# Gated merge of the two attention branches: alternating scratch tiles across DVE and ACT, and the ordering of the scaled FFN input tiles

A Trainium2 kernel in raw Bass, reviewed for correctness before it was run.

## The reference

~~~python
import math
import jax, jax.numpy as jnp
from jax import lax
import numpy as np
D_MODEL = 1024
BATCH = 1
SEQ = 1024
DEPTH = 1
DEC_BATCH = 1
DEC_SEQ = 64
PAST_LEN = 1024
CHUNK = 64
Q_BLOCK = 128
H_A = 8
DH_A = 64
H_B = 4
DH_B = 64
DV_B = 2 * DH_B
W_A = H_A * DH_A
W_B = H_B * DV_B
D_FF = 2816
CONV_W = 3
EPS = 1e-6
LAYER_IDX = 1
LAMBDA_INIT = 0.8 - 0.6 * math.exp(-0.3 * (LAYER_IDX - 1))
ALIBI_SLOPES = np.array([2.0 ** (-8.0 * (i + 1) / H_B) for i in range(H_B)], dtype=np.float32)
SPLIT_POINTS = [W_A, 2 * W_A, 3 * W_A, 3 * W_A + H_A,
                3 * W_A + H_A + W_B, 3 * W_A + H_A + 2 * W_B, 3 * W_A + H_A + 3 * W_B,
                3 * W_A + H_A + 3 * W_B + D_MODEL]
N_IN = 3 * W_A + H_A + 3 * W_B + 2 * D_MODEL
kernel_name = 'hybrid_fox_diff_convffn_stream_step'
def rms_norm(x, g):
    xf = x.astype(jnp.float32)
    y = xf * lax.rsqrt(jnp.mean(xf * xf, axis=-1, keepdims=True) + EPS)
    return (y * g.astype(jnp.float32)).astype(x.dtype)
def mixer_inputs(x, g_attn, w_in, b_f, qn_a, kn_a, qn_b, kn_b):
    B, T, _ = x.shape
    z = rms_norm(x, g_attn) @ w_in
    qa, ka, va, fa, qb, kb, vb, gate_a, gate_b = jnp.split(z, SPLIT_POINTS, axis=-1)
    qa = rms_norm(qa.reshape(B, T, H_A, DH_A), qn_a)
    ka = rms_norm(ka.reshape(B, T, H_A, DH_A), kn_a)
    va = va.reshape(B, T, H_A, DH_A)
    logf = jax.nn.log_sigmoid((fa + b_f).astype(jnp.float32))
    qb = rms_norm(qb.reshape(B, T, H_B, 2, DH_B), qn_b)
    kb = rms_norm(kb.reshape(B, T, H_B, 2, DH_B), kn_b)
    vb = vb.reshape(B, T, H_B, DV_B)
    return qa, ka, va, logf, qb, kb, vb, gate_a, gate_b
def fox_attend(q, cq, qpos, k, v, ck, kpos):
    s = jnp.einsum('bqhd,bshd->bhqs', q, k).astype(jnp.float32) * (DH_A ** -0.5)
    decay = jnp.swapaxes(cq, 1, 2)[..., :, None] - jnp.swapaxes(ck, 1, 2)[..., None, :]
    mask = kpos[None, :] <= qpos[:, None]
    s = jnp.where(mask, s + decay, -jnp.inf)
    p = jax.nn.softmax(s, axis=-1)
    return jnp.einsum('bhqs,bshd->bqhd', p.astype(v.dtype), v)
def diff_lambda(lq1, lk1, lq2, lk2):
    f32 = jnp.float32
    return (jnp.exp(jnp.sum(lq1.astype(f32) * lk1.astype(f32)))
            - jnp.exp(jnp.sum(lq2.astype(f32) * lk2.astype(f32))) + LAMBDA_INIT)
def diff_attend(q, qpos, k, v, kpos, lam):
    s = jnp.einsum('bqhmd,bshmd->bhmqs', q, k).astype(jnp.float32) * (DH_B ** -0.5)
    dist = jnp.abs(qpos[:, None] - kpos[None, :]).astype(jnp.float32)
    slopes = jnp.asarray(ALIBI_SLOPES)[:, None, None, None]
    mask = (kpos // CHUNK)[None, :] <= (qpos // CHUNK)[:, None]
    s = jnp.where(mask, s - slopes * dist, -jnp.inf)
    p = jax.nn.softmax(s, axis=-1)
    a = p[:, :, 0] - lam * p[:, :, 1]
    return jnp.einsum('bhqs,bshe->bqhe', a.astype(v.dtype), v)
def branch_merge(x, oa, ob, gate_a, gate_b, subln_b, w_oa, w_ob, w_out):
    B, T, _ = x.shape
    ob = rms_norm(ob, subln_b) * (1.0 - LAMBDA_INIT)
    ya = oa.reshape(B, T, W_A) @ w_oa
    yb = ob.reshape(B, T, W_B) @ w_ob
    m = jax.nn.sigmoid(gate_a) * ya + jax.nn.sigmoid(gate_b) * yb
    return x + m @ w_out
def conv_ffn(x, prev_u, g_ffn, w_up, conv_w, conv_b, w_down):
    T = x.shape[1]
    u = rms_norm(x, g_ffn) @ w_up
    up = jnp.concatenate([prev_u, u], axis=1)
    c = conv_w[0] * up[:, :T] + conv_w[1] * up[:, 1:T + 1] + conv_w[2] * up[:, 2:T + 2] + conv_b
    a, b = jnp.split(c, 2, axis=-1)
    out = (jax.nn.silu(a) * b) @ w_down
    return x + out, up[:, -(CONV_W - 1):]
def setup_inputs(seed: int = 0) -> dict:
    key = jax.random.key(seed)
    keys = jax.random.split(key, 28)
    def n(i, shape, scale):
        return scale * jax.random.normal(keys[i], shape, jnp.float32)
    return {
        'x_prompt': n(0, (BATCH, SEQ, D_MODEL), 1.0),
        'x_sample': n(1, (DEC_BATCH, DEC_SEQ, D_MODEL), 1.0),
        'cache_a_k': n(2, (DEC_BATCH, PAST_LEN, H_A, DH_A), 1.0),
        'cache_a_v': n(3, (DEC_BATCH, PAST_LEN, H_A, DH_A), 1.0),
        'cache_a_logf': jax.nn.log_sigmoid(2.0 + n(4, (DEC_BATCH, PAST_LEN, H_A), 1.0)),
        'cache_b_k': n(5, (DEC_BATCH, PAST_LEN, H_B, 2, DH_B), 1.0),
        'cache_b_v': n(6, (DEC_BATCH, PAST_LEN, H_B, DV_B), 1.0),
        'state_ffn_conv': n(7, (DEC_BATCH, CONV_W - 1, 2 * D_FF), 1.0),
        'g_attn': 1.0 + n(8, (D_MODEL,), 0.1),
        'w_in': n(9, (D_MODEL, N_IN), D_MODEL ** -0.5),
        'b_f': 2.0 + n(10, (H_A,), 0.5),
        'qn_a': 1.0 + n(11, (DH_A,), 0.1),
        'kn_a': 1.0 + n(12, (DH_A,), 0.1),
        'qn_b': 1.0 + n(13, (DH_B,), 0.1),
        'kn_b': 1.0 + n(14, (DH_B,), 0.1),
        'lambda_q1': n(15, (DH_B,), 0.1),
        'lambda_k1': n(16, (DH_B,), 0.1),
        'lambda_q2': n(17, (DH_B,), 0.1),
        'lambda_k2': n(18, (DH_B,), 0.1),
        'subln_b': 1.0 + n(19, (DV_B,), 0.1),
        'w_oa': n(20, (W_A, D_MODEL), W_A ** -0.5),
        'w_ob': n(21, (W_B, D_MODEL), W_B ** -0.5),
        'w_out': n(22, (D_MODEL, D_MODEL), D_MODEL ** -0.5),
        'g_ffn': 1.0 + n(23, (D_MODEL,), 0.1),
        'w_up': n(24, (D_MODEL, 2 * D_FF), D_MODEL ** -0.5),
        'conv_w': n(25, (CONV_W, 2 * D_FF), CONV_W ** -0.5),
        'conv_b': n(26, (2 * D_FF,), 0.01),
        'w_down': n(27, (D_FF, D_MODEL), D_FF ** -0.5),
    }
def reference(x_prompt, x_sample, cache_a_k, cache_a_v, cache_a_logf, cache_b_k, cache_b_v,
              state_ffn_conv, g_attn, w_in, b_f, qn_a, kn_a, qn_b, kn_b,
              lambda_q1, lambda_k1, lambda_q2, lambda_k2, subln_b, w_oa, w_ob, w_out,
              g_ffn, w_up, conv_w, conv_b, w_down):
    lam = diff_lambda(lambda_q1, lambda_k1, lambda_q2, lambda_k2)
    B, T, _ = x_prompt.shape
    qa, ka, va, logf, qb, kb, vb, ga, gb = mixer_inputs(x_prompt, g_attn, w_in, b_f, qn_a, kn_a, qn_b, kn_b)
    c = jnp.cumsum(logf, axis=1)
    pos = jnp.arange(T)
    nb = T // Q_BLOCK
    blk = lambda a: jnp.swapaxes(a.reshape((B, nb, Q_BLOCK) + a.shape[2:]), 0, 1)
    unblk = lambda a: jnp.swapaxes(a, 0, 1).reshape((B, T) + a.shape[3:])
    pos_blk = pos.reshape(nb, Q_BLOCK)
    oa = unblk(lax.map(lambda t: fox_attend(t[0], t[1], t[2], ka, va, c, pos), (blk(qa), blk(c), pos_blk)))
    ob = unblk(lax.map(lambda t: diff_attend(t[0], t[1], kb, vb, pos, lam), (blk(qb), pos_blk)))
    x1 = branch_merge(x_prompt, oa, ob, ga, gb, subln_b, w_oa, w_ob, w_out)
    y_prompt, p_conv = conv_ffn(x1, jnp.zeros((B, CONV_W - 1, 2 * D_FF), x1.dtype), g_ffn, w_up, conv_w, conv_b, w_down)
    Ts = x_sample.shape[1]
    P = cache_a_k.shape[1]
    qa_s, ka_s, va_s, logf_s, qb_s, kb_s, vb_s, ga_s, gb_s = mixer_inputs(x_sample, g_attn, w_in, b_f, qn_a, kn_a, qn_b, kn_b)
    qpos = P + jnp.arange(Ts)
    kpos = jnp.arange(P + Ts)
    ka_all = jnp.concatenate([cache_a_k.astype(ka_s.dtype), ka_s], axis=1)
    va_all = jnp.concatenate([cache_a_v.astype(va_s.dtype), va_s], axis=1)
    c_all = jnp.cumsum(jnp.concatenate([cache_a_logf.astype(jnp.float32), logf_s], axis=1), axis=1)
    kb_all = jnp.concatenate([cache_b_k.astype(kb_s.dtype), kb_s], axis=1)
    vb_all = jnp.concatenate([cache_b_v.astype(vb_s.dtype), vb_s], axis=1)
    oa_s = fox_attend(qa_s, c_all[:, P:], qpos, ka_all, va_all, c_all, kpos)
    ob_s = diff_attend(qb_s, qpos, kb_all, vb_all, kpos, lam)
    x1s = branch_merge(x_sample, oa_s, ob_s, ga_s, gb_s, subln_b, w_oa, w_ob, w_out)
    y_sample, s_conv = conv_ffn(x1s, state_ffn_conv.astype(x1s.dtype), g_ffn, w_up, conv_w, conv_b, w_down)
    return (y_prompt, y_sample,
            ka, va, logf.astype(x_prompt.dtype), kb, vb, p_conv,
            ka_s, va_s, logf_s.astype(x_sample.dtype), kb_s, vb_s, s_conv)
_drawn_inputs = setup_inputs
def setup_inputs(seed=0):
    import zlib
    import numpy as np
    out = dict(_drawn_inputs(seed))
    spreads = {}
    factors = {'cache_a_logf': 4.407, 'qn_a': 3.28, 'lambda_k2': 4.028, 'conv_b': 8.0}
    for name, (base, spread) in spreads.items():
        noise = np.random.default_rng([zlib.crc32(name.encode()), seed]).standard_normal(out[name].shape)
        drawn = base * np.exp(spread * noise) if base else spread * noise
        out[name] = __import__('jax').numpy.asarray(drawn.astype(out[name].dtype))
    for name, factor in factors.items():
        out[name] = (out[name] * factor).astype(out[name].dtype)
    return out
~~~

## The kernel before

This version failed with a data race:

~~~text
RaceCondition: Single-core race (core 0)
WRITE(mt0) without proper synchronization with prior op READ(mt0) which is DVE instruction #883, but this WRITE is only synchronized with DVE instructions through #882.
Prior Instruction I-10358 : DVE TensorScalarPtr out=[dt.float32r@m_l_set:R[DVE_tmp_10356][[8704, 128], [1, 364]]] in=[dt.float32@mt0_set:[[364, 128], [1, 364]], 0.5, dt.float32@m_h_set:R[DVE_tmp_10359][[8704, 128], [1, 364]]] op0=AluOpType.mult reverse0=False op1=AluOpType.subtract reverse1=False apply_transpose=False is_tensor_scalar_addr=False is_scalar_tensor_tensor=True is_tensor_tensor_scan=False negate_second_output=False  update:S[m_l]++1
Current Instruction I-10364 : DVE TensorScalarPtr wait:S[mg_f]>=R[DVE_tmp_10361] out=[dt.float32@mt0_set:[[364, 128], [1, 364]]] in=[dt.float32@gate0_set+364:[[1088, 128], [1, 364]], 1, dt.float32@psS_set+512:[[1536, 128], [1, 364]]] op0=AluOpType.add reverse0=False op1=AluOpType.mult reverse1=False apply_transpose=False is_tensor_scalar_addr=False is_scalar_tensor_tensor=True is_tensor_tensor_scan=False negate_second_output=False 
~~~

Parts that the change does not touch are left out, as marked.

~~~python
import math
from contextlib import ExitStack
import numpy as np
import concourse.bass as bass
from concourse import mybir
F32 = mybir.dt.float32
F32R = mybir.dt.float32r
I32 = mybir.dt.int32
ALU = mybir.AluOpType
ACT = mybir.ActivationFunctionType
AX = mybir.AxisListType.X
P = 128
D = 1024
T_P = 1024
T_S = 64
T = T_P + T_S
PAST = 1024
KB = D // P
DH = 64
H_A = 8
W_A = 512
W_B = 512
D_FF = 2816
FB = D_FF // P
EPS = 1e-6
LAMBDA_INIT = 0.8 - 0.6 * math.exp(-0.3 * (1 - 1))
BIG = 2.0 ** 100
NT = 9
CHUNKS = [(0, 364), (364, 364), (728, 360)]
Z_QA, Z_KA, Z_VA, Z_F = 0, W_A, 2 * W_A, 3 * W_A
Z_QB = 3 * W_A + H_A
Z_KB, Z_VB = Z_QB + W_B, Z_QB + 2 * W_B
Z_G = Z_QB + 3 * W_B
UNITS = 8
TILES = [7, 8, 6, 5, 4, 3, 2, 1, 0]
GROUPS = [6, 6, 5, 5]
PASSES = [(0, 0), (0, 1), (1, 0)]
PROLOGUE_PLAN = [("W", "F"), ("W", "Q"), "F0", "F1", "F2", ("FORGET",), ("W", "K"), "Q0", "Q1", "Q2", ("W", "V"),
                 "K0", "K1", "K2", "V0", "V1", "V2", "NQ0", "NQ1", "NQ2", "NK0", "NK1", "NK2", ("NORM",),
                 "VT0", "VT1", "VT2", "KT0", "KT1", "KT2", ("SPLIT",), "KC0", "KC1", ("WFIRST",)]
PROLOGUE_JOBS = [x for x in PROLOGUE_PLAN if isinstance(x, str)]
PROLOGUE_BLOCKS = {"F": (1, 1), "Q": (2, 0), "K": (3, 1), "V": (4, 0)}
# ... lines 43 to 91 left out
WEIGHTS_AFTER = {True: {"Q0": "K", "K0": "V", "V2": "G0", "G00": "G1"}, False: {"G00": "G1"}}
BLOCKS = {True: ["Q", "K", "V", "G0", "G1"], False: ["G0", "G1"]}
SLOT = {"Q": 0, "K": 1, "V": 0, "G0": 0, "G1": 1}
# ... lines 95 to 106 left out
def build(nc, ins, outs):
    ctx = ExitStack()
    sem = lambda n: ctx.enter_context(nc.semaphore(n))
# ... lines 110 to 120 left out
    x_scr = nc.dram_tensor("x_scr", (KB, P, T), F32).ap()
    gate_scr = nc.dram_tensor("gate_scr", (16, P, T), F32).ap()
    o_scr = nc.dram_tensor("o_scr", (UNITS, P, T), F32).ap()
    c_scr = nc.dram_tensor("c_scr", (2, H_A, T), F32).ap()
    def alloc(stack):
        return (lambda n, s, d=F32: stack.enter_context(nc.sbuf_tensor(n, s, d)),
                lambda n, s: stack.enter_context(nc.psum_tensor(n, s, F32)))
# ... lines 128 to 152 left out
    TGROUPS = [range(0, 3), range(3, 6), range(6, 9)]
# ... lines 154 to 166 left out
    x_tm = sb1("x_tm", [P, NT, D])
    xT = sb1("xT", [P, KB, T])
    sq1 = [sb1(f"sq1_{i}", [P, T]) for i in range(2)]
    rstd1 = sb1("rstd1", [P, T])
    rows = sb1("rows", [44, 8, P])
    all_ones = sb1("all_ones", [P, P])
    dist_i = sb1("dist_i", [P, T], I32)
    lamv = sb1("lamv", [P, 4, DH])
    lamt = sb1("lamt", [P, 2 * DH + 4])
    maskf = sb1("maskf", [P, P])
    clog_tm = sb1("clog_tm", [P, 8, H_A])
    clog = sb1("clog", [H_A, PAST])
    s1.close()
    s1b = ExitStack()
    sb1b, _ = alloc(s1b)
    fz = sb1b("fz", [H_A, T])
    fa = sb1b("fa", [H_A, T])
    fones = sb1b("fones", [H_A, T])
    logf = sb1b("logf", [H_A, T])
    csum = sb1b("csum", [H_A, 2, T])
    lf_tm = sb1b("lf_tm", [P, NT, H_A])
    s1b.close()
    s2 = ExitStack()
    sb2, _ = alloc(s2)
    qs = [sb2(f"q_{'hl'[h]}", [P, T], F32R) for h in range(2)]
    ks = [sb2(f"k_{'hl'[h]}", [P, T], F32R) for h in range(2)]
    v_hl = sb2("v_hl", [P, NT, 2, P], F32R)
    kcs = [sb2(f"kc_{'hl'[h]}", [P, PAST], F32R) for h in range(2)]
    vc_hl = sb2("vc_hl", [P, 8, 2, P], F32R)
    zq, zk, zv = (sb2(n, [P, T]) for n in ("zq", "zk", "zv"))
    sqq, sqk = (sb2(n, [P, T]) for n in ("sqq", "sqk"))
    v_tm = sb2("v_tm", [P, NT, P])
    k_tm = sb2("k_tm", [P, NT, P])
    o_tm = sb2("o_tm", [P, NT, P])
    junk = sb2("junk", [P, P])
    sc = [sb2(f"sc{m}", [P, T]) for m in range(2)]
    pt = [sb2(f"pT_{'hl'[h]}", [P, NT, P], F32R) for h in range(2)]
    cum_p = [sb2(f"cum_p{m}", [P, T_P]) for m in range(2)]
    cum_s = [sb2(f"cum_s{m}", [P, T]) for m in range(2)]
    vc_raw = sqk[:, 0:PAST].rearrange("p (t c) -> p t c", c=P)
    gate_st = [zv, sqq]
    oT_st = sqk
    s2.close()
    xact.close()
    s3 = ExitStack()
    sb3, _ = alloc(s3)
    wraw3 = [sb3(f"wraw3_{s}", [P, KB, P]) for s in range(2)]
    wsp3 = [[sb3(f"w3_{'hl'[h]}{s}", [P, KB, P], F32R) for h in range(2)] for s in range(2)]
    s3r = ExitStack()
    sb3r, _ = alloc(s3r)
    o_all = sb3r("o_all", [P, UNITS, T])
    s3r.close()
    s3m = ExitStack()
    sb3m, _ = alloc(s3m)
    ms = [sb3m(f"m_{'hl'[h]}", [P, KB, T], F32R) for h in range(2)]
    s3o = ExitStack()
    sb3o, _ = alloc(s3o)
    os_ = [sb3o(f"o_{'hl'[h]}", [P, KB, T], F32R) for h in range(2)]
    gates = [sb3o(f"gate{i}", [P, T]) for i in range(2)]
    mt = [sb3o(f"mt{i}", [P, 364]) for i in range(2)]
    s3o.close()
    s4 = ExitStack()
    sb4, _ = alloc(s4)
    x1 = sb4("x1", [P, KB, T])
    ones4 = sb4("ones4", [P, P])
    x_in = [sb4(f"x_in{i}", [P, T]) for i in range(2)]
    sq4 = [sb4(f"sq4_{i}", [P, T]) for i in range(2)]
    rstd4 = sb4("rstd4", [P, T])
    s4.close()
    s3m.close()
    s5 = ExitStack()
    sb5, _ = alloc(s5)
    x2s = [sb5(f"x2_{'hl'[h]}", [P, KB, T], F32R) for h in range(2)]
    sb5("x1_stays", [P, KB, T])
    gsp = [sb5(f"g_{'hl'[h]}", [P, max(GROUPS), T], F32R) for h in range(2)]
    TU = T + 4
    ub = [sb5(f"u{i}", [P, NT * P + 8]) for i in range(2)]
    edges = sb5("edges", [P, 4, 2 * FB])
    edge_rows = sb5("edge_rows", [4 * FB, 2, P])
    ct = [sb5(f"ct{i}", [P, TU - 2]) for i in range(2)]
    y_blk = [c[:, 0:T] for c in ct]
    y_tm = [u[:, 0:NT * P].rearrange("p (t c) -> p t c", c=P) for u in ub]
    s5.close()
    s3.close()
    names = ("ld_vec ld_x ld_xs ld_small ld_clog lf_out c_out x_out "
             "idt cst dst msk vecT vecD xT_f xT_e sq_d ms_f sqrt1 rstd_d xh_s xl_s xh_d pool1 "
             "fz_e fchain lf_d csum_d clT_f clT_e lfT_f lfT_e lam_v lam_a small_d vpad "
             "wraw_s wh_d wl_d pj_f pj_d kcl_d s_f s_d p_d rd_d ps_d cb_d t_f th_d tl_d av_f o_d om_d "
             "rs_d of_d sq_rt norm_d sph_d spl_d vch_d vcl_d dch st_v st_k st_g0 st_g1 st_o ld_vc ld_kc ld_cum "
             "w3_s0 w3_s1 w3h w3l ld_o0 ld_o1 oh_d ol_d mg_f mg_d ld_g gmul m_h m_l ld_xi0 ld_xi1 wo_f x1_d sq4_d "
             "ms4_f sqrt4 r4_d t4_s x2h x2l on4 up_f up_free u_free edge_d edge_o edgeT_f edgeT_e ct_a c1_d silu_d gm_d gh_d gl_free dn_f dn_free "
             "dst_a dst_m idr yT_f yT_free y_o0 y_o1 pads hold_dve hold_pool dchain").split()
    S = {n: sem(n) for n in names}
    def wait(e, name, value):
        if isinstance(value, int) and value <= 0:
            return
        e.wait_ge(S[name], value)
    def hold(e, name, value, own):
        if isinstance(value, int) and value <= 0:
            return
        e.wait_ge(S[name], value)
        e.sem_inc(S[own], 1)
    PLANS = {(k, n): unit_plan(k, n) for k, n in (("A", True), ("B", True), ("B", False))}
    INDEX = {kn: plan_index(p) for kn, p in PLANS.items()}
    JOBS1 = PROLOGUE_JOBS
    J_PRO, J_UNIT = len(JOBS1), len(INDEX["A", True][0])
    assert J_PRO % 2 == 0 and J_UNIT % 2 == 0 and J_UNIT == len(INDEX["B", True][0])
    J1 = {n: i + 1 for i, n in enumerate(JOBS1)}
    class Unit:
        def __init__(self, u, kind, nxt):
            self.u, self.kind, self.nxt = u, kind, nxt
            self.plan = PLANS[kind, nxt]
            self.job, self.s, self.grp = INDEX[kind, nxt]
            self.next_kind = None if not nxt else ("B" if kind == "B" or (isinstance(u, int) and u == 3) else "A")
            self.j0 = u * J_UNIT + J_PRO
            self.w0 = u * 5 + 4
            self.s0 = u * 18
            self.g0 = u * 18 if kind == "A" else u * 9 + 36
        def block(self, name):
# ... lines 286 to 295 left out
    def _(sp):
        sp.dma_start(x_tm[:, 0:8, :], x_p.rearrange("o (t p) d -> (o p) t d", p=P)).then_inc(S["ld_x"], 16)
        sp.dma_start(x_tm[0:T_S, 8, :], x_s[0]).then_inc(S["ld_xs"], 16)
        def load_w(dst, b, src):
            wait(sp, "wl_d", b - 1)
            sp.dma_start(dst, src).then_inc(S["wraw_s"], 16)
        for n, c in enumerate([Z_F, Z_QA, Z_KA, Z_VA]):
# ... lines 303 to 319 left out
        units(sp, body)
        wait(sp, "pj_f", J_PRO + 7 * J_UNIT + INDEX["B", False][0]["G12"])
        oa = w_oa.rearrange("(k p) (i s c) -> i s p k c", p=P, c=P, s=2)
        ob = w_ob.rearrange("(k p) (i s c) -> i s p k c", p=P, c=P, s=2)
# ... lines 324 to 352 left out
    def _(pool):
# ... lines 354 to 449 left out
        for fb in range(KB):
            wait(pool, "gmul", 3 * fb)
            for g in range(2):
                pool.dma_start(gates[g][:], gate_scr[g * KB + fb]).then_inc(S["ld_g"], 16)
        pool.wait_ge(S["mg_f"], 3 * KB)
        pool.wait_ge(S["gmul"], 3 * KB)
# ... lines 456 to 475 left out
    def _(pe):
# ... lines 477 to 503 left out
        for k in range(KB):
# ... lines 505 to 507 left out
            for part, (t0, t1, out) in enumerate(((0, 4, psT[:, 0:512]), (4, 8, psT[:, 512:1024]), (8, 9, psO[:, 0:T_S]))):
                wait(pe, "xT_e", 3 * (k - 1) + part + 1)
                for t in range(t0, t1):
                    if t < 8:
# ... lines 512 to 528 left out
        def job(name, n, idx, base_of, U=None):
            bank = banks[(idx - 1) % 2]
            wait(pe, "pj_d", n - 2)
            kind, c = name[:-1], int(name[-1])
            if kind in ("F", "Q", "K", "V", "G0", "G1"):
# ... lines 534 to 579 left out
        def body(U):
            u = U.u
            for it in U.plan:
# ... lines 583 to 585 left out
                elif it[0] == "S":
                    i, m = it[1:]
                    s = U.s[i, m]
                    wait(pe, "s_d", U.s0 + (s - 1))
                    if s == 1:
                        pe.wait_ge(S["spl_d"], u * 3 + 3)
# ... lines 592 to 611 left out
                elif it[0] == "T":
# ... lines 613 to 616 left out
                    else:
                        pe.wait_ge(S["cb_d"], U.grp[i, m] + (U.u * 9 - 36))
                    wait(pe, "tl_d", g - 1)
                    src = sc[m]
                    if i == 8:
                        wait(pe, "o_d", g - 1)
                    for kb in range(8 if i == 8 else i + 1):
                        r = pe.transpose(psT[:, P * kb:P * kb + P], src[:, P * kb:P * kb + P], ident[:])
# ... lines 625 to 627 left out
                elif it[0] == "AV":
                    i, m = it[1:]
                    g = U.g0 + U.grp[i, m]
                    pe.wait_ge(S["tl_d"], g)
                    wait(pe, "o_d", g - 1)
                    vc = slice(DH * m, DH * m + DH) if U.kind == "A" else slice(0, P)
                    w = vc.stop - vc.start
# ... lines 635 to 670 left out
        for fb in range(KB):
            pe.wait_ge(S["w3l"], KB + fb + 1)
            for c, (c0, m) in enumerate(CHUNKS):
                j = 3 * fb + c
                wait(pe, "x1_d", j - 1)
                split_product(banks[j % 2][:, 0:m], wsp3[fb % 2], ms, range(KB), slice(c0, c0 + m)).then_inc(S["wo_f"], 1)
            if fb >= 1:
                sums4(fb - 1)
        sums4(KB - 1)
        pe.wait_ge(S["x2l"], KB)
        pe.wait_ge(S["sqrt4"], 3)
        blk, f0 = 2 * KB, 0
# ... lines 683 to 724 left out
    def _(act):
# ... lines 726 to 763 left out
        def evacuate(name, n, idx, base_of, U=None):
# ... lines 765 to 775 left out
            elif kind in ("Q", "K"):
                z, q = (zq, sqq) if kind == "Q" else (zk, sqk)
                if c == 0:
# ... lines 779 to 781 left out
                    else:
                        act.wait_ge(S["spl_d"], U.u * 3 + 3)
                        if kind == "Q":
                            wait(act, "st_g1", U.u * 16)
                        else:
                            act.wait_ge(S["vcl_d"], U.u + 1)
                copy(z[:, tok], src)
                r = act.activation(q[:, tok], src, ACT.Square)
            elif kind == "V":
                if c == 0 and U is not None:
                    wait(act, "st_g0", U.u * 16)
                r = copy(zv[:, tok], src)
            elif kind in ("NQ", "NK"):
# ... lines 795 to 811 left out
            elif kind in ("G0", "G1"):
                g = int(kind[1])
                if c == 0 and not U.nxt:
                    act.wait_ge(S[f"st_g{g}"], U.u * 16)
                r = act.activation(gate_st[g][:, tok], src, ACT.Tanh, scale=0.5)
            elif kind == "OT":
                if c == 0:
                    act.wait_ge(S["vcl_d"], U.u + 1)
                kw = {} if U.kind == "A" else {"scale": sub_g}
                whole = (3 if c < 2 else 2) * P
                r = copy(oT_st[:, 3 * P * c:3 * P * c + whole], bank[:, 0:whole], **kw)
# ... lines 823 to 844 left out
        for it in PROLOGUE_PLAN:
# ... lines 846 to 851 left out
            elif it[0] == "FORGET":
                act.wait_ge(S["pj_d"], J1["F2"])
                act.activation(fa[:], fz[:], ACT.Abs).then_inc(S["fz_e"], 1)
                act.wait_ge(S["fz_e"], 1)
                act.activation(fa[:], fa[:], ACT.Exp, scale=-1.0).then_inc(S["fz_e"], 1)
                act.wait_ge(S["fz_e"], 2)
                act.activation(fa[:], fa[:], ACT.Ln, bias=one_t[0:H_A]).then_inc(S["fz_e"], 1)
# ... lines 859 to 867 left out
        def body(U):
            u = U.u
            for it in U.plan:
# ... lines 871 to 873 left out
                elif it[0] == "VC":
                    act.wait_ge(S["ld_vc"], u * 16 + 16)
                    wait(act, "av_f", U.g0)
                    copy(vc_hl[:, :, 0, :], vc_raw).then_inc(S["vch_d"], 1)
                elif it[0] == "S":
                    i, m = it[1:]
                    n = keys_of(i)
                    act.wait_ge(S["s_d"], U.s0 + U.s[i, m])
                    act.activation(sc[m][:, 0:n], sc[m][:, 0:n], ACT.Exp, bias=smin[:, m:m + 1], scale=-1.0,
                                   accum_out=den[:, m:m + 1]).then_inc(S["p_d"], 1)
                elif it[0] == "C":
                    i, n = it[1], keys_of(it[1])
                    c = U.grp[i, 0]
                    act.wait_ge(S["rd_d"], 72 + c + (u * 9 - 36))
                    copy(sc[1][:, 0:n], sc[1][:, 0:n], scale=rden[:, 1:2]).then_inc(S["ps_d"], 1)
                elif it[0] == "T":
                    i, m = it[1:]
                    g = U.g0 + U.grp[i, m]
                    act.wait_ge(S["t_f"], g)
                    wait(act, "av_f", g - 1)
                    nb = 8 if i == 8 else i + 1
                    r = copy(pt[0][:, 0:nb, :], psT[:, 0:P * nb].rearrange("p (t c) -> p t c", c=P))
                    if i == 8:
                        r = copy(pt[0][0:T_S, 8, :], psO[0:T_S, 256:384])
                    r.then_inc(S["th_d"], 1)
                elif it[0] == "AV":
                    i, m = it[1:]
                    g = U.g0 + U.grp[i, m]
                    act.wait_ge(S["o_d"], g)
                    if U.kind == "A":
                        act.wait_ge(S["rd_d"], g)
                        part = o_tm[:, i, DH * m:DH * m + DH]
                        copy(part, part, scale=rden[:, m:m + 1]).then_inc(S["om_d"], 1)
                    else:
                        act.activation(junk[:], o_tm[:, i, :], ACT.Square, accum_out=sumsq[:, i:i + 1]
                                       ).then_inc(S["om_d"], 1)
                elif it[0] == "W":
                    name = it[1]
                    before = {"K": U.j0, "V": U.j0 + U.job.get("Q2", 0), "G0": U.j0 + U.job.get("V2", 0),
                              "G1": U.j0 + U.job.get("K2", 0)}[name]
                    w_high(SLOT[name], U.block(name), "pj_f", before)
                elif it[0] == "WFIRST":
                    w_high(0, U.w0 + 6, "pj_f", U.j0 + U.job["G02"])
                elif it[0] == "NORM":
                    norm_roots(U)
                elif it[0] == "SPLIT":
                    split_qkv(U)
                elif it[0] == "OFIN" and U.kind == "B":
                    act.wait_ge(S["om_d"], U.g0 + 9)
                    act.activation(rsub, sumsq, ACT.Sqrt, bias=eps_t, scale=1.0 / P).then_inc(S["rs_d"], 1)
        units(act, body)
        def w3_high(s, loaded, sem_name, value):
            act.wait_ge(S[f"w3_s{s}"], loaded)
            wait(act, sem_name, value)
            copy(wsp3[s][0][:], wraw3[s][:]).then_inc(S["w3h"], 1)
        last = J_PRO + 7 * J_UNIT
        w3_high(0, 32, "pj_f", last + INDEX["B", False][0]["G12"])
        w3_high(1, 32, "pj_f", last)
        act.wait_ge(S["st_o"], 128)
        act.wait_ge(S["st_v"], 256)
        act.wait_ge(S["st_k"], 256)
        act.wait_ge(S["av_f"], 108)
        act.wait_ge(S["o_d"], 108)
        act.wait_ge(S["of_d"], 4)
        for k in range(UNITS):
            act.wait_ge(S["ld_o0" if k < 7 else "ld_o1"], 16)
            copy(os_[0][:, k, :], o_all[:, k, :]).then_inc(S["oh_d"], 1)
        def merge(i):
            for s in range(2):
                for c, (c0, m) in enumerate(CHUNKS):
                    j = i * 6 + (3 * s + c)
                    act.wait_ge(S["mg_d"], j + 1)
                    if isinstance(i, int) and j == 0:
                        act.wait_ge(S["ol_d"], UNITS)
                    copy(ms[0][:, i * 2 + s, c0:c0 + m], mt[0][:, 0:m], scale=0.5).then_inc(S["m_h"], 1)
                w3_high(s, (i * 32 + 64) if (isinstance(i, int) and i < 3) or not isinstance(i, int) else 144,
                        "mg_f", i * 6 + (3 * s + 3))
        merge(0)
        with act.Fori(1, 3) as i:
            merge(i)
        merge(3)
        for fb in range(KB):
            act.wait_ge(S["x1_d"], 3 * fb + 3)
            wait(act, "ms4_f", fb - 1)
            act.activation(sq4[fb % 2][:], x1[:, fb, :], ACT.Square).then_inc(S["sq4_d"], 1)
            w3_high(fb % 2, 128 + 16 * (fb // 2 + 2), "wo_f", 3 * fb + 3)
        act.wait_ge(S["ms4_f"], KB)
        for c, (c0, n) in enumerate(CHUNKS):
            act.activation(rstd4[:, c0:c0 + n], three[c], ACT.Sqrt, bias=eps_t).then_inc(S["sqrt4"], 1)
        for k in range(KB):
            act.wait_ge(S["t4_s"], k + 1)
            copy(x2s[0][:, k, :], sq4[k % 2][:]).then_inc(S["x2h"], 1)
        act.sem_inc(S["up_free"], 6)
        act.sem_inc(S["yT_free"], 3)
        act.wait_ge(S["x2l"], KB)
        act.wait_ge(S["pads"], 4)
        pair, f0 = 8, 0
        state = cstate.rearrange("p (r b) -> p b r", r=2)
        for gi, ng in enumerate(GROUPS):
            if gi:
                act.wait_ge(S["dn_f"], 24 * gi)
            with act.Fori(0, ng) as i:
                done = i * 6 + 6 * f0
                for h in range(2):
                    act.wait_ge(S["u_free"], i * 2 + (2 * f0 + h + 1))
                    copy(ub[h][:, T_P + 2:T_P + 4], state[:, i + (f0 + FB * h), :])
                    for c, (c0, m) in enumerate(CHUNKS):
                        x = 3 * h + c
                        act.wait_ge(S["up_f"], i * 6 + (6 * f0 + x + 1))
                        src = ring_u[x]
                        if c < 2:
                            r = copy(ub[h][:, c0 + 2:c0 + 2 + m], src[:, 0:m])
                        else:
                            copy(ub[h][:, c0 + 2:T_P + 2], src[:, 0:T_P - c0])
                            r = copy(ub[h][:, T_P + 4:TU], src[:, T_P - c0:m])
                        r.then_inc(S["up_free"], 1)
                    act.wait_ge(S[f"w3_s{h}"], i * 16 + (64 + 16 * (pair + 2)))
                    copy(wsp3[h][0][:], wraw3[h][:]).then_inc(S["w3h"], 1)
                    if h == 1:
                        act.wait_ge(S["u_free"], i * 2 + (2 * f0 + 3))
                        act.activation(ct[0][:], ct[0][:], ACT.Silu).then_inc(S["silu_d"], 1)
                    act.wait_ge(S["up_free"], i * 6 + (6 * f0 + 3 * h + 9))
                    act.wait_ge(S["gl_free"], i + (f0 + 1))
                    b = i + (f0 + FB * h)
                    act.activation(ct[h][:], ub[h][:, 2:TU], ACT.Identity, scale=taps[2][:, bass.ds(b, 1)],
                                   bias=cbias[:, bass.ds(b, 1)]).then_inc(S["ct_a"], 1)
                act.wait_ge(S["gm_d"], i + (f0 + 1))
                copy(gsp[0][:, i, 0:T_P], ct[1][:, 0:T_P])
                copy(gsp[0][:, i, T_P:T], ct[1][:, T_P + 2:TU - 2]).then_inc(S["gh_d"], 1)
            pair += ng
            f0 += ng
            final = gi == len(GROUPS) - 1
            if final:
                for x in range(2):
                    act.wait_ge(S["edgeT_f"], x + 1)
                    copy(edge_rows[:, x, :], psT[0:4 * FB, 512 * x:512 * x + P]).then_inc(S["edgeT_e"], 1)
            def down(i):
                for s in range(2):
# ... lines 1012 to 1015 left out
                    if final:
                        wait(act, f"y_o{s}", i * 32)
                        for part in range(3):
                            act.wait_ge(S["yT_f"], i * 6 + (3 * s + part + 1))
# ... lines 1020 to 1036 left out
    def _(dve):
# ... lines 1038 to 1054 left out
        dve.tensor_reduce(out=lamt[:, 128:130], in_=lamt[:, 0:128].rearrange("p (a d) -> p a d", a=2),
                          axis=AX, op=ALU.add).then_inc(S["lam_v"], 1)
        dve.wait_ge(S["lam_a"], 1)
        link(dve.tensor_tensor(neg_lam, lamt[:, 131:132], lamt[:, 130:131], ALU.subtract))
        link(dve.tensor_scalar(neg_lam, neg_lam, -LAMBDA_INIT, None, ALU.add))
        dve.wait_ge(S["dst_a"], 1)
        dve.memset(dist[0:DH, T - DH:T], BIG).then_inc(S["dst_m"], 1)
        for k in range(KB):
            dve.wait_ge(S["xT_e"], 3 * k + 3)
            wait(dve, "ms_f", k - 1)
            dve.tensor_tensor(sq1[k % 2][:], xT[:, k, :], xT[:, k, :], ALU.mult).then_inc(S["sq_d"], 1)
        dve.wait_ge(S["sqrt1"], 3)
# ... lines 1067 to 1070 left out
        def x_scaled(k):
            wait(dve, "xh_s", k - 1)
            dve.scalar_tensor_tensor(sq1[k % 2][:], xT[:, k, :], gain_attn[:, k:k + 1], rstd1[:],
                                     ALU.mult, ALU.mult).then_inc(S["xh_d"], 1)
# ... lines 1075 to 1114 left out
        for it in PROLOGUE_PLAN:
# ... lines 1116 to 1118 left out
            elif it[0] == "FORGET":
# ... lines 1120 to 1126 left out
                dve.tensor_tensor_scan(csum[:, 0, 0:T_P], fones[:, 0:T_P], logf[:, 0:T_P], 0.0,
                                       ALU.mult, ALU.add).then_inc(S["csum_d"], 1)
                dve.tensor_tensor_scan(csum[:, 1, 0:PAST], fones[:, 0:PAST], clog[:], 0.0,
                                       ALU.mult, ALU.add).then_inc(S["csum_d"], 1)
                dve.wait_ge(S["csum_d"], 2)
                dve.tensor_tensor_scan(csum[:, 1, PAST:T], fones[:, PAST:T], logf[:, T_P:T],
                                       csum[:, 1, PAST - 1:PAST], ALU.mult, ALU.add).then_inc(S["csum_d"], 1)
            elif it[0] == "W" and it[1] in ("K", "V"):
                no, slot = PROLOGUE_BLOCKS[it[1]]
# ... lines 1136 to 1142 left out
        def body(U):
# ... lines 1144 to 1147 left out
            for it in order:
# ... lines 1149 to 1159 left out
                elif it[0] == "S":
# ... lines 1161 to 1168 left out
                    hold(dve, "s_f", U.s0 + U.s[i, m], "hold_dve")
                    dve.tensor_tensor_reduce(out=sc[m][:, 0:n], in0=psS[:, 0:n], in1=term, scale=1.0, scalar=3e38,
                                             op0=ALU.add, op1=ALU.min, accum_out=smin[:, m:m + 1]
                                             ).then_inc(S["s_d"], 1)
                elif it[0] == "C":
# ... lines 1174 to 1181 left out
                    dve.scalar_tensor_tensor(sc[0][:, 0:n], sc[0][:, 0:n], rden[:, 0:1], sc[1][:, 0:n],
                                             ALU.mult, ALU.add).then_inc(S["cb_d"], 1)
                elif it[0] == "T":
                    i, m = it[1:]
                    g = U.g0 + U.grp[i, m]
                    dve.wait_ge(S["th_d"], g)
                    nb = 8 if i == 8 else i + 1
                    r = rest(pt[1][:, 0:nb, :], psT[:, 0:P * nb].rearrange("p (t c) -> p t c", c=P), pt[0][:, 0:nb, :])
                    if i == 8:
                        r = rest(pt[1][0:T_S, 8, :], psO[0:T_S, 256:384], pt[0][0:T_S, 8, :])
                    r.then_inc(S["tl_d"], 1)
                    if U.kind == "A":
                        dve.reciprocal(rden[:, m:m + 1], den[:, m:m + 1]).then_inc(S["rd_d"], 1)
                elif it[0] == "AV":
                    i, m = it[1:]
                    g = U.g0 + U.grp[i, m]
                    dve.wait_ge(S["av_f"], g)
                    if U.grp[i, m] == 1 and (not isinstance(u, int) or u > 0):
                        dve.wait_ge(S["pj_f"], U.j0)
                    w = DH if U.kind == "A" else P
                    dve.tensor_reduce(out=o_tm[:, i, w * m:w * m + w], in_=psO[:, 0:2 * w].rearrange("p (a d) -> p d a", a=2),
                                      axis=AX, op=ALU.add).then_inc(S["o_d"], 1)
                elif it[0] == "W":
                    w_low(SLOT[it[1]], U.block(it[1]))
                elif it[0] == "WFIRST":
                    w_low(0, U.w0 + 6)
                elif it[0] == "NORM":
                    base = links + n_link
                    for x, (z, q) in enumerate(((zq, sqq), (zk, sqk))):
                        g_ = ((gq_a, gk_a) if U.next_kind == "A" else (gq_b, gk_b))[x]
                        dve.wait_ge(S["sq_rt"], (u + 1) * 2 + (1 + x))
                        dve.reciprocal(q[:], q[:]).then_inc(S["dch"], 1)
                        dve.wait_ge(S["dch"], base + (x + 1))
                        r = dve.scalar_tensor_tensor(z[:], z[:], g_, q[:], ALU.mult, ALU.mult)
                    n_link += 2
                    r.then_inc(S["norm_d"], 1)
                elif it[0] == "SPLIT":
                    split_qkv(U)
                elif it[0] == "OFIN" and U.kind == "B":
                    dve.wait_ge(S["rs_d"], u - 3)
                    dve.reciprocal(rsub, rsub).then_inc(S["dch"], 1)
                    n_link += 1
                    dve.wait_ge(S["dch"], links + n_link)
                    dve.tensor_tensor(o_tm[:], o_tm[:], rsub.rearrange("p (t a) -> p t a", a=1).broadcast_to([P, NT, P]),
                                      ALU.mult).then_inc(S["of_d"], 1)
            assert not U.nxt or n_link == (2 if U.kind == "A" else 13)
        units(dve, body)
        def w3_low(s, number):
            dve.wait_ge(S["w3h"], number)
            rest(wsp3[s][1][:], wraw3[s][:], wsp3[s][0][:]).then_inc(S["w3l"], 1)
        w3_low(0, 1)
        w3_low(1, 2)
        for k in range(UNITS):
            dve.wait_ge(S["oh_d"], k + 1)
            rest(os_[1][:, k, :], o_all[:, k, :], os_[0][:, k, :]).then_inc(S["ol_d"], 1)
        def merge(i):
            for s in range(2):
                for c, (c0, m) in enumerate(CHUNKS):
                    j, x = i * 6 + (3 * s + c), (3 * s + c) % 2
                    if c == 0:
                        dve.wait_ge(S["ld_g"], i * 64 + (32 * s + 32))
                    dve.wait_ge(S["mg_f"], j + 1)
                    for g, bank in ((0, psS), (1, psT)):
                        r = dve.scalar_tensor_tensor(mt[g][:, 0:m], gates[g][:, c0:c0 + m], 1.0,
                                                     bank[:, 512 * x:512 * x + m], ALU.add, ALU.mult)
                    r.then_inc(S["gmul"], 1)
                    dve.wait_ge(S["gmul"], j + 1)
                    dve.tensor_tensor(mt[0][:, 0:m], mt[0][:, 0:m], mt[1][:, 0:m], ALU.add).then_inc(S["mg_d"], 1)
                    dve.wait_ge(S["m_h"], j + 1)
                    dve.scalar_tensor_tensor(ms[1][:, i * 2 + s, c0:c0 + m], mt[0][:, 0:m], 0.5,
                                             high_of(ms[0][:, i * 2 + s, c0:c0 + m]), ALU.mult, ALU.subtract
                                             ).then_inc(S["m_l"], 1)
                w3_low(s, i * 2 + (s + 3))
        with dve.Fori(0, 4) as i:
            merge(i)
        for fb in range(KB):
            for c, (c0, m) in enumerate(CHUNKS):
                j = 3 * fb + c
                dve.wait_ge(S["wo_f"], j + 1)
                if c == 0:
                    dve.wait_ge(S[f"ld_xi{fb % 2}"], 16 * (fb // 2 + 1))
                dve.tensor_tensor(x1[:, fb, c0:c0 + m], banks[j % 2][:, 0:m], x_in[fb % 2][:, c0:c0 + m],
                                  ALU.add).then_inc(S["x1_d"], 1)
            w3_low(fb % 2, KB + 2 + fb + 1)
        dve.wait_ge(S["sqrt4"], 3)
        link(dve.reciprocal(rstd4[:], rstd4[:]))
        dve.wait_ge(S["x1_d"], 3 * KB)
        def x2_scaled(k):
            wait(dve, "x2h", k - 1)
            dve.scalar_tensor_tensor(sq4[k % 2][:], x1[:, k, :], gain_ffn[:, k:k + 1], rstd4[:],
                                     ALU.mult, ALU.mult).then_inc(S["t4_s"], 1)
        def x2_low(k):
            dve.wait_ge(S["x2h"], k + 1)
            rest(x2s[1][:, k, :], sq4[k % 2][:], x2s[0][:, k, :]).then_inc(S["x2l"], 1)
        x2_scaled(0)
        for k in range(1, KB):
            x2_scaled(k)
            x2_low(k - 1)
        x2_low(KB - 1)
        for h in range(2):
            dve.memset(ub[h][:, 0:2], 0.0).then_inc(S["pads"], 1)
            dve.memset(ct[h][:, 0:2], 0.0).then_inc(S["pads"], 1)
        dve.sem_inc(S["u_free"], 2)
        dve.sem_inc(S["gl_free"], 1)
        dve.sem_inc(S["dn_free"], 3)
        blk, f0 = 2 * KB, 0
        for gi, ng in enumerate(GROUPS):
            with dve.Fori(0, ng) as i:
                for h in range(2):
                    b = i + (f0 + FB * h)
                    dve.wait_ge(S["ct_a"], i * 2 + (2 * f0 + h + 1))
                    dve.scalar_tensor_tensor(ct[h][:], ub[h][:, 1:TU - 1], taps[1][:, bass.ds(b, 1)], ct[h][:],
                                             ALU.mult, ALU.add).then_inc(S["c1_d"], 1)
                    gap = TU - 2 - T_P
                    dve.tensor_copy(edges[:, :, b].rearrange("p (a r) -> p a r", r=2),
                                    ub[h][:, T_P:T_P + 2 * gap].rearrange("p (a r) -> p a r", r=gap)[:, :, 0:2]
                                    ).then_inc(S["edge_d"], 1)
                    dve.wait_ge(S["c1_d"], i * 2 + (2 * f0 + h + 1))
                    dve.scalar_tensor_tensor(ct[h][:], ub[h][:, 0:TU - 2], taps[0][:, bass.ds(b, 1)], ct[h][:],
                                             ALU.mult, ALU.add).then_inc(S["u_free"], 1)
                    dve.wait_ge(S["w3h"], i * 2 + (blk + 3 + h))
                    rest(wsp3[h][1][:], wraw3[h][:], wsp3[h][0][:]).then_inc(S["w3l"], 1)
                dve.wait_ge(S["silu_d"], i + (f0 + 1))
                dve.wait_ge(S["u_free"], i * 2 + (2 * f0 + 4))
                dve.tensor_tensor(ct[1][:], ct[0][:], ct[1][:], ALU.mult).then_inc(S["gm_d"], 1)
                dve.wait_ge(S["gh_d"], i + (f0 + 1))
                rest(gsp[1][:, i, 0:T_P], ct[1][:, 0:T_P], gsp[0][:, i, 0:T_P])
                rest(gsp[1][:, i, T_P:T], ct[1][:, T_P + 2:TU - 2], gsp[0][:, i, T_P:T]).then_inc(S["gl_free"], 1)
            f0 += ng
            blk += 2 * ng
            final = gi == len(GROUPS) - 1
            def down(i):
                for s in range(2):
                    for c, (c0, m) in enumerate(CHUNKS):
                        x = 3 * s + c
                        dve.wait_ge(S["dn_f"], i * 6 + (24 * gi + x + 1))
                        now = x1[:, i * 2 + s, c0:c0 + m]
                        out = y_blk[s][:, c0:c0 + m] if final else now
                        dve.tensor_tensor(out, ring_d[x % 3][:, 0:m], now, ALU.add).then_inc(S["dn_free"], 1)
                    if not (final and isinstance(i, int)):
                        dve.wait_ge(S["w3h"], i * 2 + (blk + 3 + s))
                        rest(wsp3[s][1][:], wraw3[s][:], wsp3[s][0][:]).then_inc(S["w3l"], 1)
            if final:
                with dve.Fori(0, 3) as i:
                    down(i)
                down(3)
            else:
                with dve.Fori(0, 4) as i:
# ... lines 1330 to 1332 left out
_INS = ["x_prompt", "x_sample", "cache_a_k", "cache_a_v", "cache_a_logf", "cache_b_k", "cache_b_v",
# ... lines 1334 to 1336 left out
_OUTS = [(1, T_P, D), (1, T_S, D),
         (1, T_P, 8, 64), (1, T_P, 8, 64), (1, T_P, 8), (1, T_P, 4, 2, 64), (1, T_P, 4, 128), (1, 2, 2 * D_FF),
         (1, T_S, 8, 64), (1, T_S, 8, 64), (1, T_S, 8), (1, T_S, 4, 2, 64), (1, T_S, 4, 128), (1, 2, 2 * D_FF)]
def kernel(**inputs):
# ... lines 1341 to 1346 left out
    for name in _INS:
        a = _np.ascontiguousarray(inputs[name])
        arrays[f"in_{name}"] = a
        ins.append(nc.dram_tensor(f"in_{name}", a.shape, _mybir.dt.from_np(a.dtype), kind="ExternalInput").ap())
    for i, shape in enumerate(_OUTS):
        outs.append(nc.dram_tensor(f"out_{i}", shape, _mybir.dt.float32, kind="ExternalOutput").ap())
# ... lines 1353 to 1356 left out
~~~

## The change

The merge step computes (tanh + 1) times each branch's projection, adds the two branches and splits half the sum into high and low parts. The change gives it two sets of scratch tiles chosen by chunk parity, so that a chunk no longer writes over a tile that the preceding chunk's low-part instruction may still be reading. The stage that scales the residual for the FFN gets the matching protection: its two staging tiles are reused only once the low-part subtraction that read them has completed.

~~~diff
--- before.py
+++ after.py
@@ -222,9 +222,9 @@
     s3o = ExitStack()
     sb3o, _ = alloc(s3o)
     os_ = [sb3o(f"o_{'hl'[h]}", [P, KB, T], F32R) for h in range(2)]
     gates = [sb3o(f"gate{i}", [P, T]) for i in range(2)]
-    mt = [sb3o(f"mt{i}", [P, 364]) for i in range(2)]
+    mt = [[sb3o(f"m_{'ab'[g]}{x}", [P, 364]) for g in range(2)] for x in range(2)]
     s3o.close()
     s4 = ExitStack()
     sb4, _ = alloc(s4)
     x1 = sb4("x1", [P, KB, T])
@@ -940,13 +940,13 @@
             copy(os_[0][:, k, :], o_all[:, k, :]).then_inc(S["oh_d"], 1)
         def merge(i):
             for s in range(2):
                 for c, (c0, m) in enumerate(CHUNKS):
-                    j = i * 6 + (3 * s + c)
+                    j, x = i * 6 + (3 * s + c), (3 * s + c) % 2
                     act.wait_ge(S["mg_d"], j + 1)
                     if isinstance(i, int) and j == 0:
                         act.wait_ge(S["ol_d"], UNITS)
-                    copy(ms[0][:, i * 2 + s, c0:c0 + m], mt[0][:, 0:m], scale=0.5).then_inc(S["m_h"], 1)
+                    copy(ms[0][:, i * 2 + s, c0:c0 + m], mt[x][0][:, 0:m], scale=0.5).then_inc(S["m_h"], 1)
                 w3_high(s, (i * 32 + 64) if (isinstance(i, int) and i < 3) or not isinstance(i, int) else 144,
                         "mg_f", i * 6 + (3 * s + 3))
         merge(0)
         with act.Fori(1, 3) as i:
@@ -1241,15 +1241,15 @@
                     if c == 0:
                         dve.wait_ge(S["ld_g"], i * 64 + (32 * s + 32))
                     dve.wait_ge(S["mg_f"], j + 1)
                     for g, bank in ((0, psS), (1, psT)):
-                        r = dve.scalar_tensor_tensor(mt[g][:, 0:m], gates[g][:, c0:c0 + m], 1.0,
+                        r = dve.scalar_tensor_tensor(mt[x][g][:, 0:m], gates[g][:, c0:c0 + m], 1.0,
                                                      bank[:, 512 * x:512 * x + m], ALU.add, ALU.mult)
                     r.then_inc(S["gmul"], 1)
                     dve.wait_ge(S["gmul"], j + 1)
-                    dve.tensor_tensor(mt[0][:, 0:m], mt[0][:, 0:m], mt[1][:, 0:m], ALU.add).then_inc(S["mg_d"], 1)
+                    dve.tensor_tensor(mt[x][0][:, 0:m], mt[x][0][:, 0:m], mt[x][1][:, 0:m], ALU.add).then_inc(S["mg_d"], 1)
                     dve.wait_ge(S["m_h"], j + 1)
-                    dve.scalar_tensor_tensor(ms[1][:, i * 2 + s, c0:c0 + m], mt[0][:, 0:m], 0.5,
+                    dve.scalar_tensor_tensor(ms[1][:, i * 2 + s, c0:c0 + m], mt[x][0][:, 0:m], 0.5,
                                              high_of(ms[0][:, i * 2 + s, c0:c0 + m]), ALU.mult, ALU.subtract
                                              ).then_inc(S["m_l"], 1)
                 w3_low(s, i * 2 + (s + 3))
         with dve.Fori(0, 4) as i:
@@ -1266,9 +1266,9 @@
         dve.wait_ge(S["sqrt4"], 3)
         link(dve.reciprocal(rstd4[:], rstd4[:]))
         dve.wait_ge(S["x1_d"], 3 * KB)
         def x2_scaled(k):
-            wait(dve, "x2h", k - 1)
+            wait(dve, "x2l", k - 1)
             dve.scalar_tensor_tensor(sq4[k % 2][:], x1[:, k, :], gain_ffn[:, k:k + 1], rstd4[:],
                                      ALU.mult, ALU.mult).then_inc(S["t4_s"], 1)
         def x2_low(k):
             dve.wait_ge(S["x2h"], k + 1)
~~~

## The check

The check is the build for the chip, then a run in the instruction-level simulator with its race detector on. The run must end, and the outputs must be finite and agree with the reference within bounds. The ways it can end:

A. it passes
B. a data race: two accesses to the same memory (SBUF, PSUM or DRAM) that nothing orders, a PSUM bank conflict among them
C. a semaphore race: a wait that different increments can meet, or an increment or clear that is not ordered with a wait and can change what the wait sees
D. deadlock or hang: instructions wait on each other for ever, whether the build finds the cycle, the simulator stops, or the run times out
E. NaN or inf turns up in an output or on the way
F. wrong values: finite, but they differ from the reference by more than the check allows
G. a read of memory that was never written or still holds another tile's data, or an access out of bounds
H. the build refuses the kernel: no space, an operand or instruction that the hardware rules do not allow, or a check of the builder such as low-precision accumulation
I. the chip stops the program with an error

## The review, before the run

**Merge scratch, the reported race.** The detector wants semaphore order even between two DVE instructions, and it credits every earlier compute instruction of an engine once a later one is known complete ("through #882"). The old `mt[0]` was read by the `m_l` instruction of chunk j and written by the first multiply of chunk j+1. Only the `mg_d` add of chunk j was known complete by then, through `m_h`.

The index is now `x = (3 * s + c) % 2`. Over one trip it runs 0,1,0 for s=0 and 1,0,1 for s=1. Six chunks per trip keep x = j % 2 across the loop edge: the last chunk has x=1 and the next trip starts at 0. The tile written at j was last read at j-2.

- DVE against itself: at j-1 DVE passes `dve.wait_ge(S["gmul"], j + 1)` and then `m_h`, with j taken as that chunk's number. Both prove instructions issued after `m_l` of j-2. `mt[x][1]` was last read by the add of j-2, which is earlier still.
- DVE against ACT: ACT's copy of `mt[x][0]` raises `m_h`. DVE waited for it at j-2, before its own `m_l` instruction.
- ACT's read: `act.wait_ge(S["mg_d"], j + 1)` follows the add. ACT uses the same formula for x, and `merge(0)`, `Fori(1, 3)` and `merge(3)` all give the same parity.
- The `j == 0` test still sees a plain integer in `merge(0)`.

**Space and aliasing.** Scratch grows from 2912 to 5824 bytes per partition. Counted from the start of `s3`, the `s3o` stage ends at about 24576 + 69632 + 69632 + 8704 + 5824 = 178368. The `s5` stage already reaches about 201000, so this fits. The names `m_a0` to `m_b1` do not collide with the tensors `m_h` and `m_l`.

The added bytes lie over attention-stage tiles. Before writing them DVE has waited for `oh_d` from ACT and `mg_f` from PE, both past the units. Later they lie inside `gsp[1]`, which DVE writes long after chunk 23.

**FFN input tiles.** The order is scaled(0), scaled(1), low(0), scaled(2), and so on. `wait(dve, "x2l", k - 1)` at k=2 needs one increment, from low(0), already issued. In general it needs low(k-2), issued in the preceding trip, so there is no deadlock. low(k-2) waited for `x2h`, so ACT's read of `sq4[k % 2]` is covered as well. The first writes are covered by `ms4_f` ≥ 8, then `sqrt4`.

**Gates and weights.** Two DMAs add 32 to `ld_g` per block, and DVE waits for 32(fb+1). The next pair waits for `gmul` 3·fb. `w3h` counts 2, then 10 after the merge and 18 after w_out; the first FFN wait is 16+3 = 19.

**Stages the old run may not have reached.**
- w_out: `x1_d`, `ms4_f` ≥ fb-1 and `wo_f` order `x1`, `sq4` and the split weights.
- `ub`: `u_free` starts at 2, so ACT's wait needs the tap-0 instruction of the preceding trip on the same half. The edge copy precedes that instruction.
- `ct`: reads after writes wait for `c1_d`, `silu_d` and `u_free` +4. Reuse waits for `gl_free`, behind `gh_d`.
- ACT waits for its own `ub` copies: 6 + 6(f0+i) + 3h + 3 equals the `up_free` value.
- `gsp` reuse waits for `dn_f` 24·gi. The edge columns 1024–1025 and 1090–1091 are right.

**Least trust.** PE's waits in the omitted lines deserve it. For its first product the w_out loop shows only `w3l` ≥ KB+fb+1, and 9 is reached before chunks 21–23 are merged. A wait that proves the last `m_l` instruction complete, such as one on `m_l` for 24, must stand before it. The final transposes of `y_blk` and the sharing of PSUM between `ring_u` and `ring_d` are also unseen. None of these is touched by the change.

**Numerics.** 0.5·(1 + tanh(g/2)) is the sigmoid, and the arithmetic is unchanged.

Chances: A 66%, B 17%, C 3%, D 4%, E 1%, F 6%, G 1%, H 1%, I 1%.
Forecast: A

## The result

The version passed the check.

## Why

**What the earlier run decides.** The report names a write of `mt0` that was ordered "only synchronized with DVE instructions through #882", while the reader was #883. The reader carries `update:S[m_l]++1`, so it is the low-part instruction of a merge chunk. The writer waits on `mg_f` and reads `gate0_set+364` and `psS_set+512`, so it is the first multiply of the chunk with s=0, c=1. Being next in one engine's queue did not count as order.

**Merge tiles.** The tile pair is now chosen by `j, x = i * 6 + (3 * s + c), (3 * s + c) % 2`. One trip gives 0,1,0,1,0,1, so x equals j % 2 across the loop edge too. The tile that chunk j writes was last read by chunk j-2.

- The DVE reader is the `m_l` instruction of j-2. Chunk j-1 passes `dve.wait_ge(S["gmul"], j + 1)`, with j read as its own number. That increment comes from its second multiply, issued after the reader. The report's "through" wording shows that such a wait covers earlier DVE instructions as well.
- The ACT reader is the copy into `ms[0]`. DVE waited for its `m_h` inside chunk j-2.
- ACT reads the right tile because its `merge` has the same expression for x, and `act.wait_ge(S["mg_d"], j + 1)` follows the add.

Two small slips would have undone this. With `c % 2`, chunk c=2 of s=0 and chunk c=0 of s=1 would share a pair, and no wait shown would order the reuse there. With x computed only on DVE and a fixed pair on ACT, half the copies would read a tile that does not hold their own chunk's sum. Neither was run. An odd number of chunks per trip would bring the sharing back at the trip edge, because x is fixed when the body is built while j moves with the trip.

**FFN staging tiles.** The DVE order is scaled(0), scaled(1), low(0), scaled(2), low(1), and so on. scaled(k) writes `sq4[k % 2]`, which low(k-2), the instruction just before it, reads. The old wait on `x2h` covered only ACT's copy, so the shape is that of the reported race. `wait(dve, "x2l", k - 1)` waits for low(k-2) itself. It cannot hang, since that increment is already issued ahead of it. ACT's read stays covered, because low(k-2) waited for `x2h` first. A wait for k instead of k - 1 would need low(k-1), which stands after scaled(k) in the same queue, and DVE would stop for ever; this was not run.

**Space.** The merge stage grows by about 2900 bytes to about 178400 bytes counted from the start of `s3`, below the roughly 201000 of `s5`. The new bytes lie in the last two slots of `gsp[1]`, which DVE writes only in the FFN.

**What stays open.** The printed report speaks only of the merge. Whether the `x2h` wait would have been reported with the merge alone repaired was not run. The PE lines that order the last merged chunks before the w_out products are left out. The pass shows that the detector found nothing there, but not which wait does it. How close the outputs came to the bounds is not shown.

## On a chip

The Trainium skill's page "VectorE: DVE Perf Modes" measures that back-to-back DVE instructions do not make a read after a write safe without a semaphore; for the write after a read repaired here it gives no measurement, so nothing shown tells whether the old order would have gone wrong on a chip. Its page "ScalarE: Activation LUTs" says that `Exp` and `Sqrt` come from tables that are not fp32-exact; the margin to the reference on a chip is not shown.

## The review in hindsight

The forecast was right. The step that decided it is the walk over the parities: "Over one trip it runs 0,1,0 for s=0 and 1,0,1 for s=1", which yields "The tile written at j was last read at j-2". From there the review named the wait in chunk j-1 that proves the reader complete, and closed the DVE reader, the ACT reader and the trip edge separately. It also took the detector's rule from the words "through #882" rather than assuming that one queue is order enough.

For the FFN tiles it counted the increment that the new wait needs and placed it earlier in the same queue, which closes the deadlock. It left one thing unsaid: that the old `x2h` wait never covered low(k-2), which the order it listed puts directly before scaled(k). Stating this would have shown the last hunk to be the same fault and not mere caution.

Its least-trusted place, the PE waits around the w_out loop, was a fair choice. The shown `w3l` count of 9 does come before chunks 21 to 23 are merged, and the lines that could settle it are left out.

## What to carry to other kernels

When a race report names two instructions of one engine, treat the queue as giving no order: find the semaphore that the earlier instruction, or on an in-order engine a compute instruction issued after it, raised and that the writer's engine has waited for, directly or through another engine's increment issued after that engine waited for it (as `m_h` shows the `mg_d` add complete here), or an explicit drain between the two. Where two tiles are used in turn, check that the parity holds across inner loops and trip edges, that every engine that touches the tile computes the same index, and that a wait passed before the reuse proves each earlier reader complete. Then look for the same shape elsewhere: a wait on another engine's read does not cover the engine's own later read of the same tile.
